# A change to a kernel

A Trainium2 kernel in Tile. Each change is traced through the code before it is run; then its result is given, and at the end why.

## The inputs

From the reference program:

~~~python
D_MODEL = 1024
BATCH = 1
SEQ = 2048
DEPTH = 1
D_MIX = D_MODEL
D_RET = D_MIX // 2
D_POOL = D_MIX - D_RET
RET_HEADS = 8
RET_HEAD_DIM = D_RET // RET_HEADS
RET_CHUNK = 128
ROPE_BASE = 10000.0
POOL_WINDOWS = (2, 4, 8, 16)
POOL_GROUPS = len(POOL_WINDOWS)
POOL_GROUP_DIM = D_POOL // POOL_GROUPS
D_IN_PROJ = 4 * D_RET + D_POOL
N_EXPERTS = 32
TOP_K = 4
D_EXPERT = D_MODEL
SWIGLU_LIMIT = 7.0
SWIGLU_ALPHA = 1.702
PLE_DIM = 256
NORM_EPS = 1e-5
GN_EPS = 1e-5
D_MIX_2 = D_MODEL
ATTN_WIDTH = D_MIX_2 // 2
SSM_WIDTH = D_MIX_2 - ATTN_WIDTH
QK_NOPE_DIM = 128
QK_ROPE_DIM = 64
V_HEAD_DIM = 128
N_ATTN_HEADS = ATTN_WIDTH // V_HEAD_DIM
Q_RANK = D_MODEL // 4
KV_RANK = D_MODEL // 8
ROPE_THETA = 10000.0
Q_BLOCK = 128
SSM_GROUP_CH = 16
SSM_GROUPS = SSM_WIDTH // SSM_GROUP_CH
SSM_STATE = 64
DT_MIN = 1e-3
DT_MAX = 1e-1
EPS = 1e-6
SPLITS = (Q_RANK, KV_RANK, QK_ROPE_DIM, ATTN_WIDTH, SSM_WIDTH, SSM_WIDTH)
D_IN = sum(SPLITS)
_drawn_inputs = setup_inputs
def setup_inputs(seed=0):
    out = dict(first_inputs(seed))
    for name, value in second_inputs(seed + 1).items():
        if name != "x":
            out[name + "_2"] = value
    return out
def setup_inputs(seed=0):
    import zlib
    import numpy as np
    out = dict(_drawn_inputs(seed))
    spreads = {}
    factors = {'expert_b_gate_up': 4.244,
     'expert_b_down': 3.424,
     'norm_ple_w': 37.163,
     's5_lam_re_2': 200.0,
     'b_glu_2': 8.0,
     's5_lam_im_2': 30.176,
     's5_log_dt_2': 31.552,
     's5_b_re_2': 41.736,
     's5_b_im_2': 42.016,
     's5_c_re_2': 41.368,
     's5_c_im_2': 41.968}
    for name, (base, spread) in spreads.items():
        noise = np.random.default_rng([zlib.crc32(name.encode()), seed]).standard_normal(out[name].shape)
        drawn = base * np.exp(spread * noise) if base else spread * noise
        out[name] = __import__('jax').numpy.asarray(drawn.astype(out[name].dtype))
    for name, factor in factors.items():
        out[name] = (out[name] * factor).astype(out[name].dtype)
    return out
~~~

## The kernel

This version passes the check below. Parts that the changes do not touch are left out, as marked.

~~~python
import heapq
import math
from collections import deque
from contextlib import ExitStack
import numpy as np
import concourse.bacc as bacc
import concourse.bass as bass
import concourse.tile as tile
from concourse import mybir
from concourse.bass import ds
from concourse.bass_utils import run_bass_kernel_spmd
from concourse.masks import make_identity
# ... lines 13 to 24 left out
NE = 32
# ... lines 26 to 39 left out
CAPS = [312, 304, 296, 288, 288, 280, 280, 280, 280, 272, 272, 272, 272, 264, 264, 264] + [260] * 3 + [256] * 13
# ... lines 41 to 45 left out
def _const_table():
# ... lines 47 to 73 left out
    col[:32, 2] = CAPS
# ... lines 75 to 78 left out
class G:
    def __init__(self):
        self.tick, self.seq, self.queue = 0, 0, []
    def later(self, n, f):
        self.seq += 1
        heapq.heappush(self.queue, (self.tick + n, self.seq, f))
# ... lines 85 to 88 left out
    def steps(self, n, gen):
        def go():
            for _ in gen:
                self.later(n, go)
                break
        go()
    def drain(self):
        while self.queue:
            self.tick = max(self.tick, self.queue[0][0])
            heapq.heappop(self.queue)[2]()
def cst(S, name, rows=128):
# ... lines 100 to 103 left out
    S.nc.vector.tensor_tensor(lo, src, hi.bitcast(F32), op=OP.subtract)
# ... lines 105 to 109 left out
def piece(S, src, shape, g=None):
    nc = S.nc
    raw = S.wp.tile([128, 1024], F32, name="raw", bufs=S.wbufs[0])
    hi = S.wp.tile([128, 1024], F32R, name="whi", bufs=S.wbufs[1])
# ... lines 114 to 134 left out
def rsqrt(S, pool, v, k, out=None, tag="rs"):
# ... lines 136 to 151 left out
    S.nc.scalar.activation(junk, x, AF.Square, accum_out=out)
def rsqrt1(S, pool, v, out=None, tag="rm"):
# ... lines 154 to 168 left out
def row_rstd(S, pool, x, n, eps, out=None, tag="rm"):
# ... lines 170 to 174 left out
    return rsqrt1(S, pool, ss, out, tag=tag)
# ... lines 176 to 220 left out
def phase_a(S):
    nc, A, X = S.nc, S.A, S.X
    with ExitStack() as es:
        S.right = es.enter_context(ExitStack())
        c = S.right.enter_context(S.tc.tile_pool(name="a_c", bufs=1, side="right", reuse_waits="tile"))
        p = es.enter_context(S.tc.tile_pool(name="a_p", bufs=2, reuse_waits="tile"))
        S.ps = es.enter_context(S.tc.tile_pool(name="a_ps", bufs=2, space=PSUM, reuse_waits="tile"))
# ... lines 228 to 255 left out
        S.tt = (("rope1", 1), ("gn_d", 1), ("gn_sq", 1))
# ... lines 257 to 313 left out
        def block(b):
# ... lines 315 to 324 left out
            def u_done(t, ps):
                us[t] = p.tile([128, 512], F32, name="u", bufs=2)
                nc.scalar.mul(us[t], ps, rsA[:, b * 4 + t:b * 4 + t + 1])
                S.later(1, lambda: u_trans(t))
                if t == 3:
                    S.later(4, pool_start)
            def pool_start():
# ... lines 332 to 334 left out
                def run(g, fin):
                    if fin is not None:
                        fin()
                    if g < 4:
                        nf = pool_group(b, g, uT)
                        S.later(3, lambda: run(g + 1, nf))
# ... lines 341 to 366 left out
            def q_done(t, ps):
                q = p.tile([128, 512], F32, name="qt", bufs=3)
                rope(t, ps, "decq", q)
                S.later(2 + 4 * t, lambda: ret_t(b * 4 + t, q, k4[t], v4[t], g4[t]))
            def ret_t(i, q, k, v, sg):
# ... lines 372 to 377 left out
                S.later(1, lambda: ret_s(i, qT, kT, k, v, sg))
            def ret_s(i, qT, kT, k, v, sg):
# ... lines 380 to 389 left out
                S.later(2, lambda: ret_y(i, qT, k, v, sg, Sm))
            def ret_y(i, qT, k, v, sg, Sm):
# ... lines 392 to 423 left out
                S.later(6, lambda: ret_o(i, sg))
# ... lines 425 to 433 left out
            if b < 3:
                xs = {}
                for t in range(4):
                    i = b * 4 + 4 + t
                    S.later((2, 6, 16, 20)[t], lambda i=i: xs.__setitem__(i, norm(i)))
                    S.later((8, 12, 30, 31)[t], lambda i=i: trans(i, xs[i]))
# ... lines 440 to 444 left out
        S.drain()
def phase_b(S, p, hTs):
# ... lines 447 to 450 left out
    S.ones = c.tile([128, 128], F32, name="ones")
# ... lines 452 to 482 left out
    def post1(i, h):
# ... lines 484 to 499 left out
        S.later(3, lambda: post2(i, xm))
    def post2(i, xm):
# ... lines 502 to 508 left out
        S.later(1, lambda: post3(i, xT))
    def post3(i, xT):
# ... lines 511 to 535 left out
        S.later(1, lambda: post4(i, oh, m, macc, e4, pr))
# ... lines 537 to 539 left out
    def post4(i, oh, m, macc, e4, pr):
        ps = S.ps.tile([128, NE], F32, name="ret", bufs=2)
        nc.tensor.matmul(ps, S.ones, macc, start=True, stop=False)
# ... lines 543 to 548 left out
        for k in range(4):
            sc = nc.gpsimd.indirect_dma_start(
                out=X["list"], out_offset=bass.IndirectOffsetOnAxis(ap=dst[:, k:k + 1], axis=0),
# ... lines 552 to 568 left out
    for b in range(4):
        hh = [[None, None] for _ in range(4)]
        def done(q, b=b, hh=hh):
            def f(t, ps):
# ... lines 573 to 577 left out
                if q == 1:
                    S.later(1 + 2 * t, lambda h=hh[t]: post1(i, h))
            return f
        chunk(b, 0, done(0))
        for t in range(4):
            if b < 3:
                S.later((2, 4, 15, 16)[t], lambda i=b * 4 + 4 + t: load(i))
        if b == 3:
            for i in range(NT):
                S.later(2 + i if i < 8 else 8 + i, lambda i=i: p_turn(i))
# ... lines 588 to 590 left out
        S.xp = S.xs.enter_context(S.tc.tile_pool(name="c_x", bufs=1, side="right", reuse_waits="tile"))
        scr = p.tile([128, 2112], F32, name="sscr", tag="uT", bufs=1)
        S.steps(1, sort_experts(S, scr))
    S.later(14, sort)
    wp = A["ple_proj_w"][0].rearrange("(k p) f -> p k f", p=128)
# ... lines 596 to 607 left out
def empty_list(S, p):
# ... lines 609 to 616 left out
    lv = X["list"].rearrange("(p k c) o -> p k c o", p=128, k=4)
# ... lines 618 to 624 left out
def sort_experts(S, scr):
# ... lines 626 to 655 left out
    S.erow = c.tile([128, NE], I32, name="s_erow")
# ... lines 657 to 659 left out
    S.ecol = c.tile([NE, 1], I32, name="s_ecol")
# ... lines 661 to 672 left out
    S.nover = c.tile([1, 1], I32, name="s_nover")
# ... lines 674 to 690 left out
    S.ov = c.tile([1, 2, NOV], I32, name="s_ov")
    nc.vector.tensor_copy(S.ov[:, 0, :], ps[0:1, 0, :NOV])
    nc.vector.scalar_tensor_tensor(S.ov[:, 1, :], cst(S, "iota96", 1), 128.0, ps[0:1, 1, :NOV],
                                   op0=OP.mult, op1=OP.add)
    S.slots = {}
    start(S, 0)
def blocks(n):
    return [(o, min(128, n - o)) for o in range(0, n, 128)]
class Slot:
    pass
def fetch(S, s, entries):
    nc, X, p = S.nc, S.X, S.xp
    s.ent = p.tile([128, 3, 2], I32, name="ent", bufs=3)
    nb = len(blocks(s.n))
    nc.sync.dma_start(s.ent[:, :nb], entries.rearrange("(c p) o -> p c o", p=128))
    s.half = p.tile([128, 2, 3], I32, name="half", bufs=3)
    s.row = p.tile([128, 3], I32, name="row", bufs=3)
    nc.vector.tensor_scalar(s.row[:, :nb], s.ent[:, :nb, 0], float(T), None, op0=OP.min)
    for h in range(2):
        nc.vector.tensor_scalar(s.half[:, h, :nb], s.ent[:, :nb, 0], 2.0, float(h), op0=OP.mult, op1=OP.add)
    s.rows = []
    for b, (o, m) in enumerate(blocks(s.n)):
        r = p.tile([128, D], F32, name="rows", bufs=4)
        nc.gpsimd.indirect_dma_start(
            out=r[:m], out_offset=None, in_=X["xm"],
            in_offset=bass.IndirectOffsetOnAxis(ap=s.row[:m, b:b + 1], axis=0))
        s.rows.append(r)
def start(S, j):
    s = S.slots[j] = Slot()
    s.n = CAPS[j]
    s.e = S.nc.sync.value_load(S.erow[0:1, j:j + 1], min_val=0, max_val=NE - 1)
    fetch(S, s, S.X["list"][ds(s.e * LE, len(blocks(s.n)) * 128)])
def phase_c(S):
    nc, A, X = S.nc, S.A, S.X
    wg = A["expert_w_gate_up"][0]
    wd = A["expert_w_down"][0]
    with ExitStack() as es:
        p = es.enter_context(S.tc.tile_pool(name="c_p", bufs=2, reuse_waits="tile"))
        S.ps = es.enter_context(S.tc.tile_pool(name="c_ps", bufs=2, space=PSUM, reuse_waits="tile"))
        bgT = p.tile([128, 16, NE], F32, name="bgT", bufs=1)
        bdT = p.tile([128, 8, NE], F32, name="bdT", bufs=1)
        def biases():
            br = p.tile([NE, 2 * D], F32, name="br", bufs=1)
            nc.gpsimd.indirect_dma_start(
                out=br, out_offset=None, in_=A["expert_b_gate_up"][0],
                in_offset=bass.IndirectOffsetOnAxis(ap=S.ecol[:, 0:1], axis=0))
            bv = br.rearrange("e (f s) -> e s f", s=2)
            for s in range(2):
                ps = S.ps.tile([128, 512], F32, name="tp", bufs=2)
                for f in range(8):
                    nc.tensor.transpose(ps[:, f * NE:(f + 1) * NE], bv[:, s, f * 128:(f + 1) * 128],
                                        S.ident[:NE, :NE])
                nc.vector.tensor_scalar(bgT[:, s * 8:s * 8 + 8, :], ps[:, :8 * NE].rearrange("p (f e) -> p f e", e=NE),
                                        float(s), None, op0=OP.add)
            bd = p.tile([NE, D], F32, name="bd", tag="br", bufs=1)
            nc.gpsimd.indirect_dma_start(
                out=bd, out_offset=None, in_=A["expert_b_down"][0],
                in_offset=bass.IndirectOffsetOnAxis(ap=S.ecol[:, 0:1], axis=0))
            ps = S.ps.tile([128, 512], F32, name="tp", bufs=2)
            for f in range(8):
                nc.tensor.transpose(ps[:, f * NE:(f + 1) * NE], bd[:, f * 128:(f + 1) * 128], S.ident[:NE, :NE])
            nc.vector.tensor_copy(bdT, ps[:, :8 * NE].rearrange("p (f e) -> p f e", e=NE))
        def prepare(s, j):
            s.xT = (p.tile([128, 8, s.n], F32R, name="xTh", bufs=2), p.tile([128, 8, s.n], F32R, name="xTl", bufs=2))
            s.bias = (lambda f: bgT[:, f, j:j + 1], lambda f: bgT[:, 8 + f, j:j + 1])
            s.bd = lambda f: bdT[:, f, j:j + 1]
        def turn(s, b, q):
            o, m = blocks(s.n)[b]
            ps = S.ps.tile([128, 4, 128], F32, name="tp", bufs=2)
            for k in range(4):
                nc.tensor.transpose(ps[:, k, :m], s.rows[b][:m, (q * 4 + k) * 128:(q * 4 + k + 1) * 128],
                                    S.ident[:m, :m])
            split(S, s.xT[0][:, q * 4:q * 4 + 4, o:o + m], s.xT[1][:, q * 4:q * 4 + 4, o:o + m], ps[:, :, :m])
        def weights(src, deint):
            raw = S.wp.tile([128, 1024], F32, name="raw", bufs=S.wbufs[0])
            hi = S.wp.tile([128, 1024], F32R, name="whi", bufs=S.wbufs[1])
            lo = S.wp.tile([128, 1024], F32R, name="wlo", bufs=S.wbufs[1])
            nc.sync.dma_start(raw.rearrange("p (k f) -> p k f", k=4), src)
            rv = raw.rearrange("p (k f s) -> p k s f", k=4, s=2) if deint else \
                raw.rearrange("p (k s f) -> p k s f", k=4, s=2)
            h = hi.rearrange("p (k s f) -> p k s f", k=4, s=2)
# ... lines 772 to 784 stand in the diff
                            mm3(S, acc[g][:, :s.n], (h[:, k, g, :], lw[:, k, g, :]),
                                (s.xT[0][:, kk, :], s.xT[1][:, kk, :]), kk == 0, kk == 7)
                    if kh == 1:
                        swiglu(s, f, acc)
                    S.pump()
        def swiglu(s, f, acc):
            n = s.n
            g = p.tile([128, n], F32, name="swg")
            sg = p.tile([128, n], F32, name="sws")
            u = p.tile([128, n], F32, name="swu")
            bg, bu = s.bias
            nc.vector.tensor_scalar(g, acc[0][:, :n], bg(f), 7.0, op0=OP.add, op1=OP.min)
            nc.scalar.activation(sg, g, AF.Sigmoid, scale=1.702)
            nc.vector.tensor_scalar(u, acc[1][:, :n], bu(f), 8.0, op0=OP.add, op1=OP.min)
            nc.vector.scalar_tensor_tensor(u, u, -6.0, g, op0=OP.max, op1=OP.mult)
            nc.vector.tensor_mul(u, u, sg)
            split(S, s.aT[0][:, f, :], s.aT[1][:, f, :], u)
        def down(s, e):
            w = wd[ds(e, 1)].rearrange("o (k p) f -> p (o k) f", p=128)
            yT, adds = {}, []
            def back(h):
                for b, (o, m) in enumerate(blocks(s.n)):
                    ps = S.ps.tile([128, 512], F32, name="tp", bufs=2)
                    for k in range(4):
                        nc.tensor.transpose(ps[:m, k * 128:(k + 1) * 128], yT[h * 4 + k][:, o:o + m], S.ident)
                    y = p.tile([128, 512], F32, name="yrow", bufs=3)
                    nc.scalar.mul(y[:m], ps[:m], s.ent[:m, b, 1:2].bitcast(F32))
                    add = nc.gpsimd.indirect_dma_start(
                        out=X["h1"], out_offset=bass.IndirectOffsetOnAxis(ap=s.half[:m, h, b:b + 1], axis=0),
                        in_=y[:m], in_offset=None, compute_op=OP.add)
                    for a in adds:
                        S.tc.declare_no_dep(add.ins, a.ins, reason="an expert has no token twice")
                    adds.append(add)
            for d in range(4):
                acc = [S.ps.tile([128, 512], F32, name="acc", bufs=4) for _ in range(2)]
                for kh in range(2):
                    h, lw = weights(w[:, kh * 4:kh * 4 + 4, d * 256:(d + 1) * 256], False)
                    for g in range(2):
                        for k in range(4):
                            kk = kh * 4 + k
                            mm3(S, acc[g][:, :s.n], (h[:, k, g, :], lw[:, k, g, :]),
                                (s.aT[0][:, kk, :], s.aT[1][:, kk, :]), kk == 0, kk == 7)
                    if kh == 1:
                        for g in range(2):
                            t = p.tile([128, s.n], F32, name="yT", bufs=8)
                            nc.scalar.activation(t, acc[g][:, :s.n], AF.Identity, bias=s.bd(d * 2 + g))
                            yT[d * 2 + g] = t
                        if d % 2 == 1:
                            S.later(2, lambda d=d: back(d // 2))
                    S.pump()
# ... lines 835 to 856 stand in the diff
            s.n = 128
            e = nc.sync.value_load(S.ov[0:1, 0, ds(i, 1)], min_val=0, max_val=NE - 1)
            r = nc.sync.value_load(S.ov[0:1, 1, ds(i, 1)], min_val=0, max_val=(NE - 1) * LE + T)
            b2 = p.tile([128, 8, 2], F32, name="b2", bufs=1)
            nc.sync.dma_start(b2, A["expert_b_gate_up"][0][ds(e, 1)].rearrange("o (f p s) -> p (o f) s", p=128, s=2),
                              allow_slow_non_contiguous=True)
            b1 = p.tile([128, 8], F32, name="b1", bufs=1)
            nc.sync.dma_start(b1, A["expert_b_down"][0][ds(e, 1)].rearrange("o (f p) -> p (o f)", p=128),
                              allow_slow_non_contiguous=True)
            nc.vector.tensor_scalar(b2[:, :, 1], b2[:, :, 1], 1.0, None, op0=OP.add)
            s.bias = (lambda f: b2[:, f, 0:1], lambda f: b2[:, f, 1:2])
            s.bd = lambda f: b1[:, f:f + 1]
            fetch(S, s, X["list"][ds(r, 128)])
            s.xT = (p.tile([128, 8, s.n], F32R, name="xTh", bufs=2), p.tile([128, 8, s.n], F32R, name="xTl", bufs=2))
            for q in range(2):
                turn(s, 0, q)
# ... lines 873 to 878 stand in the diff
    for kp in range(nk // 2):
        wh, wl = piece(S, src(kp), (2, cols), None if g is None else g[:, kp * 2:kp * 2 + 2])
        for t in range(4):
            for k in range(2):
                kk = kp * 2 + k
                mm3(S, acc[t], (hT[t][0][:, kk, :], hT[t][1][:, kk, :]), (wh[:, k, :], wl[:, k, :]),
                    kk == 0, kk == nk - 1)
            if kp == nk // 2 - 1:
                done(t, acc[t])
            S.pump()
def phase_dz(S):
    nc, A, X = S.nc, S.A, S.X
    with ExitStack() as es:
        p = es.enter_context(S.tc.tile_pool(name="d_p", bufs=2, reuse_waits="tile"))
        S.ps = es.enter_context(S.tc.tile_pool(name="d_ps", bufs=2, space=PSUM, reuse_waits="tile"))
        h2 = X["h1"][0:2 * T].rearrange("(p i q) d -> p i (q d)", i=NT, q=2)
        wpg = A["ple_gate_w"][0].rearrange("(k p) f -> p k f", p=128)
        w_in = A["w_in_2"][0].rearrange("(k p) f -> p k f", p=128)
        w_uq = A["w_uq_2"][0].rearrange("(k p) (h d) -> p k h d", p=128, d=192)
        w_ukv = A["w_ukv_2"][0]
        hT, hh = {}, {}
        order(p, (("stg", 512, 4), ("go", D, 1), ("hTl", D, 8), ("hTh", D, 8, 4), ("zTh", 1536, 1), ("zTl", 1536, 1), ("zn", 512, 3),
                  ("kr", 64, 2), ("krh", 64, 2), ("rope2", 256, 1), ("kst", 512, 1), ("qr", 256, 2), ("qrs", 256, 2),
                  ("uqr_h", 512, 1), ("uqr_l", 512, 1), ("gz", 384, 1), ("cos", 512, 1), ("sin", 512, 1),
                  ("sins", D, 1), ("sq_j", 512, 1), ("g_fin", D, 1), ("hg", D, 1), ("sig", 512, 2), ("ppl", 512, 2),
                  ("h", D, 8)))
        rsD = p.tile([128, NT], F32, name="rsD", bufs=1)
        ssD = p.tile([128, NT], F32, name="ssD", bufs=1)
        ss1 = p.tile([128, NT], F32, name="ss1", bufs=1)
        ss2 = p.tile([128, NT], F32, name="ss2", bufs=1)
        rsZ = p.tile([128, NT], F32, name="rsZ", bufs=1)
        def accs(n):
            return [S.ps.tile([128, 512], F32, name="acc", bufs=4)[:, :n] for _ in range(4)]
        def turn(i, x):
            hi = p.tile([128, 8, 128], F32R, name="hTh", bufs=8)
            lo = p.tile([128, 8, 128], F32R, name="hTl", bufs=8)
            for q in range(2):
                ps = S.ps.tile([128, 4, 128], F32, name="tp", bufs=2)
                transposes(S, ps, x[:, q * 512:(q + 1) * 512], 4)
                split(S, hi[:, q * 4:q * 4 + 4, :], lo[:, q * 4:q * 4 + 4, :], ps)
            return hi, lo
        def d_prep(i):
            hh[i] = p.tile([128, D], F32, name="h", bufs=8)
            nc.gpsimd.dma_start(hh[i], h2[:, i, :])
            squares(S, p, hh[i], D, ssD[:, i:i + 1])
            if i % 4 == 3:
                g = slice(i - 3, i + 1)
                nc.vector.tensor_scalar(ssD[:, g], ssD[:, g], 1.0 / D, 1e-5, op0=OP.mult, op1=OP.add)
                rsqrt(S, p, ssD[:, g], 4, rsD[:, g])
        def d_turn(i):
            hT[i] = turn(i, hh[i])
        for t in range(4):
            d_prep(t)
        g_ple = columns(S, p, A["norm_ple_w"], "g_ple")
        for t in range(4):
            d_turn(t)
        gzc = columns(S, p, A["final_norm_w"].rearrange("(o f) -> o f", o=1), "gzc")
        g_pre = columns(S, p, A["pre_norm_g_2"], "g_pre")
        nc.vector.tensor_mul(gzc, gzc, g_pre)
        g_fin = p.tile([128, D], F32, name="g_fin", bufs=1)
        nc.sync.dma_start(g_fin, bcast_row(A["final_norm_w"], D))
        pos = load_positions(S, p, A["positions_2"], True)
        cos = p.tile([128, 16, 32], F32, name="cos", bufs=1)
        sin = p.tile([128, 16, 32], F32, name="sin", bufs=1)
        S.tt = (("sig", 2), ("ppl", 2), ("stg", 4))
        trig(S, p, pos, cos, sin)
        sins = p.tile([128, 16, 2, 32], F32, name="sins", bufs=1)
        nc.vector.tensor_scalar(sins[:, :, 0, :], sin, -1.0, None, op0=OP.mult)
        nc.vector.tensor_copy(sins[:, :, 1, :], sin)
        gz = p.tile([128, 384], F32, name="gz", bufs=1)
        nc.sync.dma_start(gz[:, 0:256], bcast_row(A["q_norm_g_2"], 256))
        nc.sync.dma_start(gz[:, 256:384], bcast_row(A["kv_norm_g_2"], 128))
        go = p.tile([128, D], F32, name="go", bufs=1)
        nc.sync.dma_start(go[:, 0:512], bcast_row(A["attn_out_g_2"], 512))
        nc.sync.dma_start(go[:, 512:1024], bcast_row(A["ssm_out_g_2"], 512))
        def d_done(b, q):
            def f(t, ps):
                i = b * 4 + t
                sg = p.tile([128, 512], F32, name="sig", bufs=2)
                pp = p.tile([128, 512], F32, name="ppl", bufs=2)
# ... lines 959 to 963 left out
                if q == 1:
                    S.later((2 if b == 0 else 20) + 4 * t, lambda: z_prep(i))
# ... lines 966 to 983 left out
        def z_turn(i):
            hT["z", i] = turn(i, hh[i])
# ... lines 986 to 1003 left out
        def c0_done(b):
            zT[b] = (p.tile([128, 3, 512], F32R, name="zTh", bufs=1), p.tile([128, 3, 512], F32R, name="zTl", bufs=1))
            def f(t, ps):
                zn = p.tile([128, 512], F32, name="zn", bufs=3)
                nc.scalar.activation(zn[:, 0:448], ps, AF.Copy, scale=rsZ[:, b * 4 + t:b * 4 + t + 1])
                S.later(1, lambda: c0_norm(b, t, zn))
            return f
        def c0_norm(b, t, zn):
# ... lines 1012 to 1026 left out
            S.later(4, lambda: z_t(b, t, zn))
# ... lines 1028 to 1048 left out
            wh = S.wp.tile([128, 1024], F32R, name="whi", bufs=S.wbufs[1])
# ... lines 1050 to 1105 left out
        def d_group(b):
            if b == 0:
                for t in range(4):
                    S.later((1, 6, 11, 16)[t], lambda i=4 + t: d_prep(i))
                    S.later((8, 14, 20, 26)[t], lambda i=4 + t: d_turn(i))
            else:
                for t in range(4):
                    S.later((4, 8, 12, 30)[t], lambda i=b * 4 - 4 + t: z_turn(i))
# ... lines 1114 to 1116 left out
        def z_group(b):
# ... lines 1118 to 1120 left out
            if b < 2:
                for t in range(4):
                    i = b * 4 + 8 + t
                    S.later((40, 44, 48, 52)[t], lambda i=i: d_prep(i))
                    S.later((46, 50, 54, 60)[t], lambda i=i: d_turn(i))
            elif b == 2:
                for t in range(4):
                    S.later((8, 16, 24, 32)[t], lambda i=12 + t: z_turn(i))
            ch(0, 448, c0_done(b))
            S.later(10, lambda b=b: S.steps(1, heads(b)))
# ... lines 1131 to 1142 left out
        S.drain()
# ... lines 1144 to 1164 left out
        raw = p.tile([32, 2, 64], F32, name="v5_raw", bufs=1)
# ... lines 1166 to 1284 left out
            raw = p.tile([128, 2, 64], F32, name="v5_craw", bufs=1)
# ... lines 1286 to 1346 left out
            dg = p.tile([16, 4, 16], F32, name="v5_dg", bufs=1)
# ... lines 1348 to 1352 left out
def s5_main(S, p):
# ... lines 1354 to 1380 left out
    for e8 in range(4):
        XS = [p.tile([128, 8, 128], F32, name="m5_X%d" % c, bufs=1) for c in range(2)]
        UG = []
        for c4 in (2 * e8, 2 * e8 + 1):
# ... lines 1385 to 1395 left out
            for g2 in range(2):
                ps = S.ps.tile([128, 4, 128], F32, name="s5", bufs=S.s5bufs)
# ... lines 1398 to 1403 left out
            for c in range(2):
                ps = S.ps.tile([128, 4, 128], F32, name="s5", bufs=S.s5bufs)
# ... lines 1406 to 1452 left out
        for c4 in (2 * e8, 2 * e8 + 1):
# ... lines 1454 to 1469 left out
            for g2 in range(2):
                ps = S.ps.tile([128, 2, 256], F32, name="s5", bufs=S.s5bufs)
# ... lines 1472 to 1483 left out
def phase_att(S):
    nc, A, X = S.nc, S.A, S.X
    scale = 192.0 ** -0.5
    with ExitStack() as es:
        p = es.enter_context(S.tc.tile_pool(name="e_p", bufs=2, reuse_waits="tile"))
        S.ps = es.enter_context(S.tc.tile_pool(name="e_ps", bufs=2, space=PSUM, reuse_waits="tile"))
        S.s5bufs = 1
        order(p, (("mx", 4, 2), ("nm", 1, 2), ("dn", 4, 2), ("rd", 1, 6), ("ph", 512, 3), ("pl", 512, 3), ("P", 512, 12),
                  ("ot", 256, 1), ("a2", 256, 2), ("vh", 512, 6), ("vl", 512, 6), ("ld", 512, 2), ("qh", 512, 2),
                  ("ql", 512, 2), ("krT", T, 1), ("kh", 512, 6), ("kl", 512, 6)))
        krT = p.tile([128, T], F32R, name="krT", bufs=1)
        early = dict(name="ld", tag="P", bufs=12)
        def load(src, hname, lname, bufs, kw=dict(name="ld", bufs=2)):
# ... lines 1497 to 1503 left out
        def load_k(h, c, *kw):
            return load(X["kT"][h, :, c * 512:(c + 1) * 512], "kh", "kl", 6, *kw)
# ... lines 1506 to 1517 left out
        K, V, Q = {}, {}, {}
        Q[0, 0] = load_q(0, 0)
        for c in range(4):
            ld = p.tile([128, 512], F32, **early)
            nc.sync.dma_start(ld, X["krT"][:, c * 512:(c + 1) * 512])
            nc.scalar.activation(krT[:, c * 512:(c + 1) * 512], ld, AF.Copy)
            K[0, c] = load_k(0, c, early)
        tq, mq = deque(), deque()
        def pv(h, b, P, rden):
            R = {}
            def turn(s):
                ps = S.ps.tile([128, 2, 2, 128], F32, name="tp", bufs=2)
                for kk in range(2):
                    kt = s * 2 + kk
                    for t in range(2):
                        nc.tensor.transpose(ps[:, kk, t, :], P[t][kt // 4][:, (kt % 4) * 128:(kt % 4 + 1) * 128], S.ident)
                ph = p.tile([128, 2, 256], F32R, name="ph", bufs=3)
                pl = p.tile([128, 2, 256], F32R, name="pl", bufs=3)
                split(S, ph, pl, ps.rearrange("p k t q -> p k (t q)"))
                return lambda: mult(s, ph, pl)
            def mult(s, ph, pl):
                if s == 0:
                    R["o"] = S.ps.tile([128, 256], F32, name="o", bufs=1)
                o = R["o"]
                for kk in range(2):
                    kt = s * 2 + kk
                    vs = slice((kt % 4) * 128, (kt % 4 + 1) * 128)
                    vh, vl = V[h, kt // 4]
                    mm3(S, o, (vh[:, vs], vl[:, vs]), (ph[:, kk, :], pl[:, kk, :]), kt == 0, kt == 15)
                if s == 7:
                    ot = p.tile([128, 256], F32, name="ot", bufs=1)
                    nc.scalar.activation(ot, o, AF.Copy)
                    S.later(1, lambda: out(ot))
            def out(ot):
                ps = S.ps.tile([128, 2, 2, 128], F32, name="tp", bufs=2)
                transposes(S, ps[:, 0], ot, 2)
                a2 = p.tile([128, 2, 128], F32, name="a2", bufs=2)
                for t in range(2):
                    nc.scalar.mul(a2[:, t, :], ps[:, 0, t, :], rden[t])
                nc.gpsimd.dma_start(X["ag"][b * 2:b * 2 + 2, :, 0, h * 128:(h + 1) * 128].rearrange("i p d -> p i d"), a2)
            for s in range(8):
                tq.append(lambda s=s: turn(s))
        def step():
            if tq:
                mq.append(tq.popleft()())
            if mq and (len(mq) > 2 or not tq):
                mq.popleft()()
            S.pump()
        def background():
            yield from s5_main(S, S.sp)
            yield from f_prep(S)
        S.later(18, lambda: S.steps(1, background()))
        for h in range(4):
            for b in range(8):
                nh, nb = (h, b + 1) if b < 7 else (h + 1, 0)
                P, rden = [], []
                for t in range(2):
                    Sc = [S.ps.tile([128, 512], F32, name="sc%d" % c, bufs=1) for c in range(4)]
                    mx = p.tile([128, 4], F32, name="mx", bufs=2)
                    qh, ql = Q[h, b]
                    ts, tr = slice(t * 128, (t + 1) * 128), slice(256 + t * 128, 256 + (t + 1) * 128)
                    for c in range(4):
                        kh, kl = K[h, c]
                        cs = slice(c * 512, (c + 1) * 512)
                        mm3(S, Sc[c], (qh[:, ts], ql[:, ts]), (kh, kl), True, False)
                        nc.tensor.matmul(Sc[c], qh[:, tr], krT[:, cs], start=False, stop=False)
                        nc.tensor.matmul(Sc[c], ql[0:64, tr], krT[0:64, cs], start=False, stop=True)
                        nc.vector.tensor_reduce(mx[:, c:c + 1], Sc[c], axis=AX.X, op=OP.max)
                        if c in (1, 2):
                            step()
                    nm = p.tile([128, 1], F32, name="nm", bufs=2)
                    nc.vector.tensor_reduce(nm, mx, axis=AX.X, op=OP.max)
                    nc.vector.tensor_scalar(nm, nm, -scale, None, op0=OP.mult)
                    dn = p.tile([128, 4], F32, name="dn", bufs=2)
                    pt = []
                    for c in range(4):
                        pt.append(p.tile([128, 512], F32, name="P", bufs=12))
                        nc.scalar.activation(pt[c], Sc[c], AF.Exp, bias=nm[:, 0:1], scale=scale, accum_out=dn[:, c:c + 1])
                        if c % 2:
                            step()
                    rd = p.tile([128, 1], F32, name="rd", bufs=6)
                    nc.vector.tensor_reduce(rd, dn, axis=AX.X, op=OP.add)
# ... lines 1600 to 1607 stand in the diff
                    if h < 3 and b >= 6:
                        c = (b - 6) * 2 + t
                        K[h + 1, c] = load_k(h + 1, c)
                if h < 3 and b >= 6:
                    for c in ((b - 6) * 2, (b - 6) * 2 + 1):
                        V[h + 1, c] = load_v(h + 1, c)
                pv(h, b, P, rden)
        while tq or mq:
            step()
        S.drain()
def gelu(S, i):
    nc = S.nc
    y = S.sp.tile([128, 2, 512], F32, name="gl", tag="m5_u", bufs=2)
    y, t = y[:, 0], y[:, 1]
    nc.sync.dma_start(y, S.X["ys"][i])
    nc.scalar.activation(t, y, AF.Square)
    nc.vector.tensor_scalar(t, t, 0.044715, 1.0, op0=OP.mult, op1=OP.add)
    nc.vector.tensor_mul(t, t, y)
    nc.scalar.activation(t, t, AF.Sigmoid, scale=2.0 * math.sqrt(2.0 / math.pi))
    g = S.sp.tile([128, 512], F32, name="ge", bufs=4)
    nc.vector.tensor_mul(g, y, t)
    S.F["ge", i] = g
def gelu_turn(S, i, tag, bufs):
    hi = S.sp.tile([128, 4, 128], F32R, name="gTh", bufs=3)
    lo = S.sp.tile([128, 4, 128], F32R, name="gTl", bufs=3)
    ps = S.ps.tile([128, 4, 128], F32, name=tag, bufs=bufs)
    transposes(S, ps, S.F["ge", i], 4)
    split(S, hi, lo, ps)
    S.F["gT", i] = hi, lo
def w_out_row(S, k, hi, lo):
    raw = S.sp.tile([128, D], F32, name="w_raw", tag="m5_u", bufs=2)
    S.nc.sync.dma_start(raw, S.A["w_out_2"][0, k * 128:(k + 1) * 128, :])
    split(S, hi, lo, raw)
    S.F["wo", k] = hi, lo
def f_prep(S):
    nc, A, sp = S.nc, S.A, S.sp
    S.F = {}
    w_glu = A["w_glu_2"][0].rearrange("(k p) f -> p k f", p=128)
    for j in range(2):
        raw = sp.tile([128, 2, 512], F32, name="w_raw", tag="m5_u", bufs=2)
        nc.sync.dma_start(raw, w_glu[:, 2 * j:2 * j + 2, :])
        hi = sp.tile([128, 2, 512], F32R, name="wgh", tag="m5_U", bufs=2)
        lo = sp.tile([128, 2, 512], F32R, name="wgl", tag="m5_X%d" % j, bufs=1)
        yield
        split(S, hi, lo, raw)
        for k in range(2):
            S.F["wg", 2 * j + k] = hi[:, k], lo[:, k]
        yield
    S.F["g_post"] = sp.tile([128, D], F32, name="g_post", tag="m5_ys", bufs=2)
    nc.sync.dma_start(S.F["g_post"], bcast_row(A["post_norm_g_2"], D))
    S.F["bgl"] = sp.tile([128, 512], F32, name="bgl", tag="m5_ys", bufs=2)
    nc.sync.dma_start(S.F["bgl"], bcast_row(A["b_glu_2"], 512))
    for j in range(2):
        hi = sp.tile([128, 2, D], F32R, name="woh", tag="m5_w", bufs=4)
        lo = sp.tile([128, 2, D], F32R, name="wol", tag="m5_w", bufs=4)
        for k in range(2):
            w_out_row(S, 2 * j + k, hi[:, k], lo[:, k])
            yield
            yield
    for i in range(4):
        gelu(S, i)
        yield
    for i in range(3):
        yield
        gelu_turn(S, i, "s5", 1)
def phase_f(S):
    nc, A, X, F = S.nc, S.A, S.X, S.F
    with ExitStack() as es:
        p = es.enter_context(S.tc.tile_pool(name="f_p", bufs=2, reuse_waits="tile"))
        S.ps = es.enter_context(S.tc.tile_pool(name="f_ps", bufs=2, space=PSUM, reuse_waits="tile"))
        order(p, (("sg", 512, 2), ("mo", D, 3), ("hg", D, 2), ("mix", D, 3), ("hTh", D, 2), ("hTl", D, 2), ("fj", 512, 1),
                  ("ag", 1536, 3), ("woh", D, 4), ("wol", D, 4)))
        def load(name, src, n=512, bufs=2):
            t = p.tile([128, n], F32, name=name, bufs=bufs)
            nc.sync.dma_start(t, src)
            return t
        def rstd(x):
            ss = p.tile([128, 1], F32, name="ra_ss", bufs=4)
            j = p.tile([128, 512], F32, name="fj", bufs=1)
            nc.scalar.activation(j, x, AF.Square, accum_out=ss)
# ... lines 1688 to 1695 left out
        def glu(i):
            ps = S.ps.tile([128, 512], F32, name="acc", bufs=2)
            for k in range(4):
                mm3(S, ps, [x[:, k, :] for x in F["gT", i]], F["wg", k], k == 0, k == 3)
# ... lines 1700 to 1762 left out
SCRATCH = {
    "mixT": [NT, 128, 8, 128], "h1": [2 * TR, 512], "xm": [T + 1, D], "list": [NE * LE, 2], "pp": [NT, 128, D], "x2": [NT, 128, D],
# ... lines 1765 to 1769 left out
    S.tc, S.nc, S.A = tc, tc.nc, A
    S.wbufs = (3, 3)
    S.es = ExitStack()
    S.cp = S.es.enter_context(tc.tile_pool(name="cst", bufs=1))
    S.ident = S.cp.tile([128, 128], F32, name="ident")
    make_identity(S.nc, S.ident)
    S.cst = S.cp.tile([128, CST.shape[1]], F32, name="cstt")
    S.nc.sync.dma_start(S.cst, A["cst"])
    S.rs1 = S.cp.tile([128, NT], F32, name="rs1")
def order(p, tags):
    for name, n, bufs, *first in tags:
        for _ in range(first[0] if first else bufs):
# ... lines 1782 to 1784 left out
    S.wp = es.enter_context(S.tc.tile_pool(name="wp", bufs=3, reuse_waits="tile"))
    return es
def whole(tc, A):
    S = G()
    setup(S, tc, A)
    dp = S.es.enter_context(tc.tile_pool(name="dram", bufs=1, space=DRAM))
    S.X = {n: dp.tile(s, I32 if n == "list" else F32, name="x_" + n) for n, s in SCRATCH.items()}
# ... lines 1792 to 1805 left out
def kernel(**inputs):
# ... lines 1807 to 1809 left out
    A = {n: nc.dram_tensor(n, v.shape, mybir.dt.from_np(v.dtype), kind="ExternalInput").ap() for n, v in arrays.items()}
    A["out"] = nc.dram_tensor("out", (1, T, D), F32, kind="ExternalOutput").ap()
# ... lines 1812 to 1815 left out
~~~

## The check

Each version is built for the chip and then run in the instruction-level simulator with its race detector on. The run must end, and the outputs must be finite and agree with the reference within bounds. A version can fail by a data race, a semaphore race, a deadlock, NaN or inf, wrong values, a read of memory that it has not written, or a refusal by the build. The simulator fills memory that was never written with NaN and refuses most reads of bytes that still belong to an earlier tile. Tile gives a tile its slot at its first write; tiles of one tag take their slots in the order in which the code first writes them, while other ready work may be reordered; a deadlock over slots is found when the kernel is built.

## Change 1, to the kernel above

~~~diff
--- before.py
+++ after.py
@@ -772,13 +772,14 @@
             lw = lo.rearrange("p (k s f) -> p k s f", k=4, s=2)
             split(S, h, lw, rv)
             return h, lw
-        def gate_up(s, e):
+        def gate_up(s, e, first=()):
             w = wg[ds(e, 1)].rearrange("o (k p) f -> p (o k) f", p=128)
             s.aT = (p.tile([128, 8, s.n], F32R, name="aTh", bufs=1), p.tile([128, 8, s.n], F32R, name="aTl", bufs=1))
+            ready = list(first)
             for f in range(8):
                 acc = [S.ps.tile([128, 512], F32, name="acc", bufs=4) for _ in range(2)]
                 for kh in range(2):
-                    h, lw = weights(w[:, kh * 4:kh * 4 + 4, f * 256:(f + 1) * 256], True)
+                    h, lw = ready.pop(0) if ready else weights(w[:, kh * 4:kh * 4 + 4, f * 256:(f + 1) * 256], True)
                     for g in range(2):
                         for k in range(4):
                             kk = kh * 4 + k
@@ -835,22 +836,7 @@
         def s5():
             S.steps(3, s5_prep(S, es.enter_context(S.tc.tile_pool(name="c_s5", bufs=1, reuse_waits="tile"))))
         slots = S.slots
-        prepare(slots[0], 0)
-        for i in range(len(blocks(CAPS[0])) * 2):
-            turn(slots[0], i // 2, i % 2)
-        S.later(1, biases)
-        for j in range(NE):
-            if j + 1 < NE:
-                S.later(1, lambda j=j: start(S, j + 1))
-                for i in range(len(blocks(CAPS[j + 1])) * 2):
-                    if i == 0:
-                        S.later(8, lambda j=j: prepare(slots[j + 1], j + 1))
-                    S.later(8 + 2 * i, lambda j=j, i=i: turn(slots[j + 1], i // 2, i % 2))
-            if j == 1:
-                S.later(2, s5)
-            gate_up(slots[j], slots[j].e)
-            down(slots[j], slots[j].e)
-        S.drain()
+        ready = ()
         n = nc.values_load(S.nover[0:1, 0:1], min_val=0, max_val=NOV)
         with S.tc.For_i(0, n, 1) as i:
             s = Slot()
@@ -873,6 +859,22 @@
             gate_up(s, e)
             down(s, e)
             S.drain()
+        prepare(slots[0], 0)
+        for i in range(len(blocks(CAPS[0])) * 2):
+            turn(slots[0], i // 2, i % 2)
+        S.later(1, biases)
+        for j in range(NE):
+            if j + 1 < NE:
+                S.later(1, lambda j=j: start(S, j + 1))
+                for i in range(len(blocks(CAPS[j + 1])) * 2):
+                    if i == 0:
+                        S.later(8, lambda j=j: prepare(slots[j + 1], j + 1))
+                    S.later(8 + 2 * i, lambda j=j, i=i: turn(slots[j + 1], i // 2, i % 2))
+            if j == 1:
+                S.later(2, s5)
+            gate_up(slots[j], slots[j].e, ready if j == 0 else ())
+            down(slots[j], slots[j].e)
+        S.drain()
 def perm(ap):
     return ap.rearrange("(p t) d -> p t d", t=16)
 def dense(S, hT, cols, acc, src, nk, done, g=None):
@@ -1600,8 +1602,8 @@
                     nc.vector.reciprocal(rd, rd)
                     P.append(pt)
                     rden.append(rd[:, 0:1])
-                    if h == b == t == 0:
-                        for c in range(4):
+                    if h == b == 0:
+                        for c in (2 * t, 2 * t + 1):
                             V[0, c] = load_v(0, c)
                     if t == 0 and nh < 4:
                         Q[nh, nb] = load_q(nh, nb)
~~~

### Trace

1. Hunks in order.
 - `gate_up(s, e, first=())`: adds `ready = list(first)`, and `h, lw` come from `ready.pop(0)` or from `weights(...)`. Tags `raw`, `whi`, `wlo`.
 - The static block (`prepare(slots[0], 0)` through `S.drain()`) leaves its place and `ready = ()` stands there.
 - The same block reappears after the `For_i` loop, with `ready if j == 0 else ()`. Tags `rows`, `ent`, `half`, `row`, `xTh/xTl`, `aTh/aTl`, `acc`, `tp`, `b1`, `b2`, `swg`, `yT`; DRAM `h1`.
 - `phase_att`: at h == b == 0, V chunks load as (0,1) at t=0 and (2,3) at t=1. Tags `ld`, `vh`, `vl`.

2. Is `first` ever non-empty? `ready = ()` is the only binding in `phase_c`, so `list(first)` is `[]` and `[] or weights` always calls `weights`. The loop's `gate_up(s, e)` uses the default. All 16 weight pieces load as before.

3. Names read by the loop before the static block: `S.nover`, `S.ov`, `s.ent`, `X["list"]`. In `sort_experts`, `S.nover` and `S.ov` are written before `S.slots = {}` and `start(S, 0)`. `slots = S.slots` succeeds before either order, so the generator has finished. The loop defines its own `s.bias` from `b2` and `s.bd` from `b1`, and never reads `bgT` or `bdT`. Those are written by `biases`, now queued after the loop and pumped in `gate_up` of j=0 as before, with tick offsets unchanged.

4. Could leftover queued callbacks be traced into the loop body through `S.pump()` or its `S.drain()`? The removed block's drain emptied the queue before. `phase_a` ends with a printed `S.drain()`, and `phase_b` takes that phase's `p`; its call line is left out. `start(S, 0)` is the last act of sorting and queues nothing. No printed line leaves work pending.

5. Slots held across the loop: `start(S, 0)` with n=312 gives blocks (0,128), (128,128), (256,56).
 - `rows` has 4 slots: slot 0 holds 3 until its turns, which now follow the loop. The loop's one block (n=128) takes the fourth.
 - `ent`, `half`: 1 of 3 held, the loop takes a second.
 - `xTh/xTl`: 0 of 2 held, the loop takes one. `aTh/aTl`: none held.
 - `yrow`: two tiles in the loop against 3; `yT`: 8 against 8; `acc`: 2 per step against 4.
 After the loop, `start(S, 1)` (n=304) wants 3 `rows`: one is free, the others follow the turns of slot 0, which are traced earlier. No cycle; the fit of `rows` is exact, 3 + 1 = 4.

6. First-use sizes: `xTh` is now first made at `[128, 8, 128]` and later `[128, 8, 312]`; likewise `aTh`, `swg`, `yT`. Would the slot be too small? A tag's slot is sized to the largest tile of that tag, and allocation is scheduled at context exit, so 312 columns are reserved. Tags `b1` and `b2` add 96 bytes that existed before. No growth in total.

7. Register lifetime: `s.e = S.nc.sync.value_load(...)` of slot 0 is loaded before the loop and used after it in `wg[ds(e, 1)]` and `wd[ds(e, 1)]`, on the sync queue throughout. It is a loaded value, and the loop loads `e` and `r` into values of its own; register allocation is automatic. This is a new span across a back edge; nothing printed overwrites it.

8. DRAM order on `h1`: `declare_no_dep` covers only `adds` of one `down`. An accumulating DMA beside an earlier one on the same bytes can lose updates unless the earlier one's semaphore is waited for, as the Trainium skill's DMA page says. Loop adds against j=0 adds keep their tracked dependency on the `h1` tile; iterations are parted by the back-edge drain and barrier. The overflow and static entries of an expert add different tokens, so only rounding order changes.

9. Slot 0's gathers may be in flight at loop entry. Tile generates the waits, and the back edge drains before resetting semaphores; the old order likewise entered with adds outstanding.

10. V loads: `pv(h, b, P, rden)` comes after both t passes, and `mult` reads `V[h, kt // 4]` only from queued turns. At h=b=0 `tq` is empty until then, so V[0,0..3] all exist. `ld` order becomes V0, V1, Q, V2, V3 in 2 slots, each consumed by its own load; `vh/vl` take 4 of 6. No wait of a reader for its own load is reversed.

11. The riskiest new access is the loop's `rows` tile beside slot 0's three, closed by `bufs=4` and the loop's single 128-row block. The register held over the loop comes next. No fault was found; the forecast is a pass.

Verdict before the run: it passes the check (chance of passing: 77 in 100).

### Result

The version passed the check.

## Why change 1 passed

A near version deadlocked:

~~~text
DeadlockException: Deadlock detected!
Tile whi_8699 (needed by I-8632, BassTileLoopBlock from kernel.py::842) is waiting for a slot of tag 'whi' (without tag= or offset=, a tile's tag is its name) of pool 'wp' (bufs=3); only 2 of that tag's slots are held (by whi_8607, whi_8613), but this control-flow block can't start until as many are free as its body uses.
Tile v5_raw_10815 (needed by I-10816, InstDMACopy from kernel.py::1169) is waiting for a slot of tag 'v5_raw' (without tag= or offset=, a tile's tag is its name) of pool 'c_s5' (bufs=1); all of that tag's slots are held by v5_raw_10705.
[cut]
~~~

From that version to this one:

~~~diff
--- before.py
+++ after.py
@@ -837,6 +837,5 @@
             S.steps(3, s5_prep(S, es.enter_context(S.tc.tile_pool(name="c_s5", bufs=1, reuse_waits="tile"))))
         slots = S.slots
-        w0 = wg[ds(slots[0].e, 1)].rearrange("o (k p) f -> p (o k) f", p=128)
-        ready = [weights(w0[:, kh * 4:kh * 4 + 4, 0:256], True) for kh in range(2)]
+        ready = ()
         n = nc.values_load(S.nover[0:1, 0:1], min_val=0, max_val=NOV)
         with S.tc.For_i(0, n, 1) as i:
~~~

The risk is holding slots across `with S.tc.For_i(0, n, 1) as i:` when their readers come after it. The rule comes from the message: the control-flow block "can't start until as many are free as its body uses".

The near version made two `weights(...)` pieces before the loop, `for kh in range(2)`. Their last readers are in `gate_up(slots[0], ...)` for j=0, now after the loop. `whi` has three slots, from `S.wbufs = (3, 3)`. The two tiles named, whi_8607 and whi_8613, are likely those pieces, so one slot was free. The body makes 16 pieces in `gate_up` and 8 in `down`, which likely cycle through all three slots. The loop waited for slots that only code after it would free. The `v5_raw` entry is likely a consequence.

Here `ready = ()` makes no tile before the loop, `list(first)` is empty, and `wp` keeps nothing for a later reader. Slot 0 does hold tiles, yet enough slots remain:
- `rows`: three held of `bufs=4`, and the body's one 128-row block needs one.
- `ent` and `half`: one held of three, one needed; `row` of slot 0 is read only by its gathers, before the loop.
- `xTh`, `xTl`, `aTh`, `aTl`: none held, since `prepare(slots[0], 0)` and slot 0's `gate_up` both follow the loop.

The trace in hindsight. Step 5 decided it, with step 2: held tiles were counted against the loop's needs, and 3 + 1 = 4 `rows` recounts correctly. The rule that the block waits for its body's slots was not stated, and `raw`, `whi`, `wlo` were not counted, though step 2's empty `first` means no weight piece is held. No step that the forecast rests on is false. Step 1 does list `b1` and `b2` among the moved block's tags, which is wrong: only the loop body makes them.

Step 4 rests on left-out lines: `S.later(14, sort)` is printed, but the call of `phase_b` is not, so the print does not show that the `S.drain()` of `phase_a` comes after it. Step 8's different tokens rest on the unprinted list layout, and step 10 on the unprinted bodies of `load`, `load_v` and `load_q`. The pass settles the slot fit. It tests the register kept over the loop and the order of the adds only as far as the check's inputs make the loop body run, and the value of `S.nover` is not printed. A run on a chip is not run.

To carry over. When code is moved behind a Tile loop, count for each tag the tiles written before the loop but read after it, and check that the slots left over cover what the loop body uses.
